# A change to a kernel

A Trainium2 kernel in Tile. Each change is traced through the code before it is run; then its result is given, and at the end why.

## The inputs

From the reference program:

~~~python
D_MODEL = 1024
BATCH = 1
SEQ = 2048
DEPTH = 1
MEM_LEN = 256
D_MIX = 2 * D_MODEL
EPS = 1e-6
ATT_HEADS = 8
ATT_KV_HEADS = 2
ATT_HEAD_DIM = 64
ATT_Q_W = ATT_HEADS * ATT_HEAD_DIM
ATT_KV_W = ATT_KV_HEADS * ATT_HEAD_DIM
WINDOW = 128
ATT_BLOCK = 128
ROPE_THETA = 500000.0
ROPE_DIM = ATT_HEAD_DIM // 4
SSD_HEADS = 16
SSD_HEAD_DIM = 64
SSD_WIDTH = SSD_HEADS * SSD_HEAD_DIM
SSD_GROUPS = 2
SSD_STATE = 128
SSD_CONV = 5
SSD_CHUNK = 128
SSD_XBC_W = SSD_WIDTH + 2 * SSD_GROUPS * SSD_STATE
SSD_DT_W = 2 * SSD_HEADS
XATT_HEADS = 4
XATT_HEAD_DIM = 128
XATT_W = XATT_HEADS * XATT_HEAD_DIM
D_FF = 4 * D_MODEL
IN_SPLITS = [ATT_Q_W, ATT_KV_W, ATT_KV_W, SSD_WIDTH, SSD_XBC_W, SSD_DT_W, XATT_W]
D_IN = ATT_Q_W + 2 * ATT_KV_W + SSD_WIDTH + SSD_XBC_W + SSD_DT_W + XATT_W
kernel_name = "hybrid_swa_ssd_memxattn_block"
_drawn_inputs = setup_inputs
def setup_inputs(seed: int = 0) -> dict:
    key = jax.random.key(seed)
    ks = jax.random.split(key, 24)
    nrm = lambda k, shape, fan_in: jax.random.normal(k, shape, jnp.float32) * (fan_in ** -0.5)
    gain = lambda k, n: 1.0 + 0.02 * jax.random.normal(k, (DEPTH, n), jnp.float32)
    dt0 = jnp.exp(jax.random.uniform(ks[10], (DEPTH, 2, SSD_HEADS), jnp.float32,
                                     minval=np.log(1e-3), maxval=np.log(1e-1)))
    dt_bias = dt0 + jnp.log(-jnp.expm1(-dt0))
    a_log = jnp.log(jax.random.uniform(ks[11], (DEPTH, 2, SSD_HEADS), jnp.float32,
                                       minval=1.0, maxval=16.0))
    return {
        "x": jax.random.normal(ks[0], (BATCH, SEQ, D_MODEL), jnp.float32),
        "mem": jax.random.normal(ks[1], (BATCH, MEM_LEN, D_MODEL), jnp.float32),
        "norm_mix_w": gain(ks[2], D_MODEL),
        "w_in": nrm(ks[3], (DEPTH, D_MODEL, D_IN), D_MODEL),
        "q_norm_w": gain(ks[4], ATT_HEAD_DIM),
        "k_norm_w": gain(ks[5], ATT_HEAD_DIM),
        "attn_sink": 0.5 * jax.random.normal(ks[6], (DEPTH, ATT_HEADS), jnp.float32),
        "conv_w": nrm(ks[7], (DEPTH, SSD_CONV, SSD_XBC_W), SSD_CONV),
        "conv_b": 0.02 * jax.random.normal(ks[8], (DEPTH, SSD_XBC_W), jnp.float32),
        "dt_bias_f": dt_bias[:, 0],
        "dt_bias_b": dt_bias[:, 1],
        "a_log_f": a_log[:, 0],
        "a_log_b": a_log[:, 1],
        "ssd_d": 1.0 + 0.1 * jax.random.normal(ks[9], (DEPTH, SSD_HEADS), jnp.float32),
        "ssd_norm_w": gain(ks[12], SSD_WIDTH),
        "mem_norm_w": gain(ks[13], D_MODEL),
        "w_mem_kv": nrm(ks[14], (DEPTH, D_MODEL, 2 * XATT_W), D_MODEL),
        "xq_norm_w": gain(ks[15], XATT_HEAD_DIM),
        "xk_norm_w": gain(ks[16], XATT_HEAD_DIM),
        "w_out": nrm(ks[17], (DEPTH, D_MIX, D_MODEL), D_MIX),
        "norm_mlp_w": gain(ks[18], D_MODEL),
        "w_mlp_up": nrm(ks[19], (DEPTH, D_MODEL, D_FF), D_MODEL),
        "w_mlp_down": nrm(ks[20], (DEPTH, D_FF, D_MODEL), D_FF),
    }
def setup_inputs(seed=0):
    import zlib
    import numpy as np
    out = dict(_drawn_inputs(seed))
    spreads = {}
    factors = {'norm_mix_w': 2.956,
     'q_norm_w': 8.0,
     'k_norm_w': 8.0,
     'attn_sink': 8.0,
     'conv_b': 2.95,
     'ssd_norm_w': 4.731,
     'mem_norm_w': 8.0,
     'xq_norm_w': 8.0,
     'xk_norm_w': 8.0,
     'norm_mlp_w': 3.536}
    for name, (base, spread) in spreads.items():
        noise = np.random.default_rng([zlib.crc32(name.encode()), seed]).standard_normal(out[name].shape)
        drawn = base * np.exp(spread * noise) if base else spread * noise
        out[name] = __import__('jax').numpy.asarray(drawn.astype(out[name].dtype))
    for name, factor in factors.items():
        out[name] = (out[name] * factor).astype(out[name].dtype)
    return out
~~~

## The kernel

This version passes the check below. Parts that the changes do not touch are left out, as marked.

~~~python
import heapq
import numpy as np
import concourse.bass as bass
import concourse.tile as tile
from concourse import mybir
from concourse.masks import make_identity
from concourse._compat import with_exitstack
F32 = mybir.dt.float32
F32R = mybir.dt.float32r
I32 = mybir.dt.int32
AF = mybir.ActivationFunctionType
ALU = mybir.AluOpType
AX = mybir.AxisListType
PSUM = bass.MemoryType.PSUM
DRAM = bass.MemoryType.DRAM
P = 128
D = 1024
T = 2048
NJ = T // P
KT = D // P
HALF = 1024
HJ = HALF // P
BLK = 512
NFF = 32
NCH = 4
ORDER = (1, 5, 6, 3, 7, 2, 4)
EPS = 1e-6
NEG = -1.0e30
NXC = 12
COLS = (("w_mix", 8), ("w_mem", 8), ("w_mlp", 8), ("w_ssd", 8), ("cw", 60), ("cb", 12), ("sd", 8), ("cos", 128), ("sin", 128))
ROWS = (("qw", 64), ("kw", 64), ("xqw", 128), ("xkw", 128), ("sink", 8), ("dtb", 32), ("al", 32))
NCOL, NROW = sum(n for _, n in COLS), sum(n for _, n in ROWS)
XST_W = 1280
CELL = 32
class View:
    def __init__(self, home, ap):
        self.home, self.ap = home, ap
        self.dtype = ap.dtype
    def __getitem__(self, k):
        return View(self.home, self.ap[k])
    def __getattr__(self, name):
        if name not in ("rearrange", "bitcast", "unsqueeze", "broadcast_to"):
            raise AttributeError(name)
        return lambda *a, **k: View(self.home, getattr(self.ap, name)(*a, **k))
    @property
    def shape(self):
        return self.ap.shape
    @property
    def psum(self):
        return isinstance(self.home, int)
# ... lines 51 to 53 left out
class Program:
    RAW = {"DVE": 130, "ACT": 250, "POOL": 105, "PE": 0, "SP": 0}
    LAT = {("PE", "ACT"): 200, ("PE", "DVE"): 200, ("PE", "POOL"): 225, ("ACT", "DVE"): 145, ("ACT", "PE"): 262,
# ... lines 57 to 72 left out
    def shape(self, n, dt):
        if (n, dt) not in self.blanks:
            self.blanks[n, dt] = self.blank.dram_tensor(f"blank{len(self.blanks)}", [P, n], dt, kind="Internal").ap()
        return self.blanks[n, dt]
    def use(self, region, n, dt, use):
# ... lines 78 to 81 left out
        def make():
            self.made[key] = self.pool.tile([P, n], dt, tag=region, name=f"{region}_{use}")
# ... lines 84 to 92 left out
    def psum(self):
        self.nvid += 1
        return View(self.nvid, self.bank0)
# ... lines 96 to 123 left out
        lo, hi = starts // cell, (starts + run - 1) // cell
# ... lines 125 to 129 left out
    def free(x):
        n = 1
        for d in (x.ap.ap if isinstance(x, View) else x.ap)[1:]:
            n *= d[1]
        return n
# ... lines 135 to 179 left out
        def dep(i, lat):
            if deps.get(i, -1) < lat:
                deps[i] = lat
# ... lines 183 to 311 left out
    def schedule(self):
        self.plan()
        order, bank, ops = self.order, self.bank, self.ops
        tiles = [self.ppool.tile([P, 512], F32, name=f"bank{b}", tag=f"bank{b}") for b in range(self.nbanks)]
        def fix(x):
            if not isinstance(x, View):
                return x
            t = tiles[bank[x.home]] if x.psum else self.made[x.home]
            ap = bass.AP(tensor=t.tensor, offset=x.ap.offset, ap=x.ap.ap)
            return ap if ap.dtype == x.dtype else ap.bitcast(x.dtype)
# ... lines 322 to 326 left out
    def __init__(self, prog, real, eng):
        self._p, self._r, self._e = prog, real, eng
    def __getattr__(self, name):
        fn = getattr(self._r, name)
        return lambda *a, **k: self._p.add(self._e, fn, name, a, k)
class Memory:
    def __init__(self, prog):
        self.prog, self.tags, self.count, self.uses, self.size = prog, {}, {}, {}, {}
    def use(self, region, dt, **tags):
        size = {t: -(-n // CELL) * CELL for t, (n, _) in tags.items()}
        total = sum(size[t] * b for t, (_, b) in tags.items())
        k = self.uses[region] = self.uses.get(region, -1) + 1
        self.size[region] = max(self.size.get(region, 0), total)
        v = self.prog.use(region, total, dt, k)
        at = 0
        for t, (_, b) in tags.items():
            self.tags[t] = (v, at, size[t], b, dt)
            self.count[t] = 0
            at += size[t] * b
    def tile(self, shape, dt, tag):
        v, at, n, k, held = self.tags[tag]
        i = self.count[tag]
        self.count[tag] += 1
        need = int(np.prod(shape[1:]))
        assert need <= n and dt == held, (tag, need, n, dt)
        at += (i % k) * n
        v = v[:shape[0], at:at + need]
        axes = "abcde"[:len(shape) - 1]
        if len(axes) > 1:
            v = v.rearrange("p (%s) -> p %s" % (" ".join(axes), " ".join(axes)), **dict(zip(axes, shape[1:])))
        return v
class Hybrid:
    def __init__(self, ctx, tc, a):
        self.ctx, self.tc, self.a = ctx, tc, a
        sb = ctx.enter_context(tc.tile_pool(name="sb", bufs=1))
        pp = ctx.enter_context(tc.tile_pool(name="pp", bufs=1, space=PSUM))
        self.nc = Program(tc, sb, pp, 8)
        self.mem = Memory(self.nc)
    def load(self, out, in_):
        return self.nc.sync.dma_start(out, in_)
    def store(self, out, in_):
        return self.nc.sync.dma_start(out, in_)
    def split(self, hi, lo, src, scale=None, pool=False):
        nc = self.nc
        if scale is None:
            nc.scalar.copy(hi, src)
            (nc.gpsimd if pool else nc.vector).tensor_tensor(lo, src, hi.bitcast(F32), ALU.subtract)
        else:
            nc.scalar.activation(hi, src, AF.Copy, scale=scale)
            nc.vector.scalar_tensor_tensor(lo, src, scale, hi.bitcast(F32), ALU.mult, ALU.subtract)
    def weights(self, pool, src, shape, pre="w", gp=False):
        nw = int(np.prod(shape))
        raw = pool.tile([P, 1024], F32, "raw" if pre == "w" else pre + "r")
        hi = pool.tile([P, 1024], F32R, pre + "h")
        lo = pool.tile([P, 1024], F32R, pre + "l")
        self.load(raw[:, :nw], src)
        self.split(hi[:, :nw], lo[:, :nw], raw[:, :nw], pool=gp)
        v = lambda t: t[:, :nw].rearrange("p (a b) -> p a b", a=shape[0])
        return v(hi), v(lo)
    def rsqrt(self, pool, v, n):
        nc = self.nc
        y = pool.tile([P, 32], F32, "nr_y")[:, :n]
        h = pool.tile([P, 32], F32, "nr_h")[:, :n]
        t = pool.tile([P, 32], F32, "nr_t")[:, :n]
        nc.vector.tensor_scalar(y.bitcast(I32), v.bitcast(I32), -0.5, 1597463007.0, ALU.mult, ALU.add)
        nc.vector.tensor_scalar(h, v, -0.5, None, ALU.mult)
        for _ in range(3):
            nc.vector.tensor_tensor(t, y, y, ALU.mult)
            nc.vector.tensor_tensor(t, t, h, ALU.mult)
            nc.vector.scalar_tensor_tensor(y, t, 1.5, y, ALU.add, ALU.mult)
        return y
    def ps(self):
        return self.nc.psum()
    def constants(self):
# ... lines 401 to 405 left out
        def c(name, shape):
            return self.mem.tile([P] + shape, F32, "c_" + name)
        self.ident = c("ident", [P])
# ... lines 409 to 424 left out
        cols, rows = c("cols", [NCOL]), c("rows", [NROW])
        self.load(cols, a["cols"])
        def cut(t, table, name, shape=None):
            at = sum(n for k, n in table[:[k for k, _ in table].index(name)])
            v = t[:, at:at + dict(table)[name]]
            return v.rearrange("p (a b) -> p a b", a=shape[0]) if shape else v
# ... lines 431 to 439 left out
        self.acs = c("acs", [NJ, 32])
# ... lines 441 to 451 left out
    def memory(self):
        m = self.mem
        m.use("small", F32, nr_y=(32, 3), nr_h=(32, 3), nr_t=(32, 3), nr_v=(32, 3), xmx=(32, 2), xsm=(32, 2),
              amx=(32, 3), ang=(32, 3), asm=(32, 3), aes=(32, 3), rm=(32, 1), s2=(32, 2))
    def memory1(self):
        m = self.mem
        for i, (h, l) in enumerate((("X0", "X1"), ("X2", "X3"))):
            m.use(h, F32R, **{f"xh{k}": (1024, 1) for k in range(4 * i, 4 * i + 4)})
            m.use(l, F32R, **{f"xl{k}": (1024, 1) for k in range(4 * i, 4 * i + 4)})
        m.use("W0", F32R, wh=(1024, 4))
        m.use("W1", F32R, wl=(1024, 4))
        m.use("A0", F32R, kmh=(1024, 1), kml=(1024, 1), xqh=(512, 1), xql=(512, 1), kt=(512, 1), ko=(512, 1))
        m.use("A1", F32R, qt=(1024, 1), qs=(1024, 1), mh=(512, 2), ml=(512, 2))
        m.use("B", F32, pre=(1030, 2), cacc=(1026, 2), stg=(1024, 2), tm=(512, 3), bbt=(256, 2))
        m.use("Z", F32, raw=(1024, 2), rrow=(1024, 1), vd=(160, 1), kk=(128, 1), rp_u=(128, 1))
        m.use("C", F32, state=(1024, 2), vm=(1024, 1), rp_w=(128, 1))
    def memory2(self):
# ... lines 469 to 472 left out
        m.use("Z", F32, zwr=(1024, 1), zraw=(512, 2), zrow=(512, 1), zt=(512, 2))
        m.use("A1", F32R, mv=(1024, 1), sr=(P, 1), sel=(P, 3), qs=(512, 2), kw=(768, 2))
        m.use("X2", F32, xb=(1536, 2), y=(512, 2))
        m.use("X3", F32, ap=(1536, 2), ysq=(512, 1), ao=(256, 2))
# ... lines 477 to 480 left out
    def memory3(self):
        m = self.mem
        for i, (h, l) in enumerate((("X0", "X1"), ("A0", "A1"), ("X2", "X3"), ("W0", "W1"))):
            m.use(h, F32R, **{f"woh{i}": (1024, 4)})
            m.use(l, F32R, **{f"wol{i}": (1024, 4)})
        m.use("Z", F32, raw=(1024, 3))
        m.use("B", F32, row=(1024, 4), xn=(1024, 3), ar=(512, 2))
        m.use("C", F32, mb=(512, 6))
        m.use("E", F32R, ms=(1024, 3))
        m.use("late", F32R, ah=(512, 4), al=(512, 4))
# ... lines 491 to 505 left out
    def scratch(self):
        dp = self.ctx.enter_context(self.tc.tile_pool(name="dram", bufs=1, space=DRAM))
        d = lambda name, shape, dt=F32: dp.tile(shape, dt, name=name, tag=name)
        self.r_d = d("r_d", [T])
        self.xbc_d = d("xbc_d", [NJ, P, NXC, P])
        self.xst_d = d("xst_d", [NJ, P, XST_W])
        self.v_d = d("v_d", [NJ, P, P])
        self.k_d = d("k_d", [P, 4, T])
        self.q_d = d("q_d", [NJ, P, 8 * P])
        self.row_d = d("row_d", [2, NJ, 2, 2, 8, 2, P])
        self.erow_d = d("erow_d", [NJ, 2, 2, 8, P])
        self.pb_d = d("pb_d", [NJ, P, D])
        self.z_d = d("z_d", [NJ, P, 8, P])
        self.mix_d = d("mix_d", [NJ, P, 16, P])
        self.x1_d = d("x1_d", [T, D])
        self.xc_d = d("xc_d", [2, 8, 2, 4, P, BLK])
    def bcast(self, ap, shape):
        return ap.unsqueeze(2).broadcast_to(shape)
    def over(self, ap, n):
        return ap.unsqueeze(1).broadcast_to([P, n, ap.shape[1]])
    def head_norm(self, pool, ps, nh, hd, r, w, out):
        nc = self.nc
        v3 = lambda t: t.rearrange("p (h d) -> p h d", h=nh)
        sq = pool.tile([P, 512], F32, "tm")[:, :nh * hd]
        nc.scalar.activation(sq, ps, AF.Square, scale=r)
        v = pool.tile([P, 16], F32, "nr_v")[:, :nh]
        nc.vector.reduce_sum(v, v3(sq), axis=AX.X)
        nc.vector.tensor_scalar(v, v, 1.0 / hd, EPS, ALU.mult, ALU.add)
        rs = self.rsqrt(pool, v, nh)
        nc.vector.tensor_scalar(rs, rs, r, None, ALU.mult)
        nc.vector.tensor_tensor(v3(out), v3(ps), self.over(w, nh), ALU.mult)
        nc.gpsimd.tensor_tensor(v3(out), v3(out), self.bcast(rs, [P, nh, hd]), ALU.mult)
    def rope(self, pool, t, nh, j):
        nc = self.nc
        tv = t.rearrange("p (h d) -> p h d", h=nh)
        pair = tv[:, :, 0:16].rearrange("p h (b e) -> p h b e", b=2)
        u = pool.tile([P, 8, 2, 8], F32, "rp_u")[:, :nh]
        w = pool.tile([P, 8, 2, 8], F32, "rp_w")[:, :nh]
        full = lambda x: x.unsqueeze(1).unsqueeze(1).broadcast_to([P, nh, 2, 8])
        nc.gpsimd.tensor_tensor(u, pair, full(self.cos[:, j, :]), ALU.mult)
        nc.gpsimd.tensor_tensor(w, pair, full(self.sin[:, j, :]), ALU.mult)
        nc.gpsimd.tensor_tensor(tv[:, :, 0:8], u[:, :, 0, :], w[:, :, 1, :], ALU.subtract)
        nc.gpsimd.tensor_tensor(tv[:, :, 8:16], u[:, :, 1, :], w[:, :, 0, :], ALU.add)
    def mm3(self, out, sh, sl, mh, ml, first, last):
        mm = self.nc.tensor.matmul
        mm(out, sh, mh, start=first, stop=False)
        mm(out, sh, ml, start=False, stop=False)
        mm(out, sl, mh, start=False, stop=last)
    def mem_kv(self, pool):
        nc, a = self.nc, self.a
        rm = self.mem.tile([P, 2], F32, "rm")
        for m in range(2):
            raw = pool.tile([P, 1024], F32, "stg")
            self.load(raw, a["mem"][m * P:(m + 1) * P, :])
            nc.scalar.activation(raw, raw, AF.Square, accum_out=rm[:, m:m + 1])
        nc.vector.tensor_scalar(rm, rm, 1.0 / D, EPS, ALU.mult, ALU.add)
        nc.vector.tensor_copy(rm, self.rsqrt(pool, rm, 2))
        self.kmh = pool.tile([P, 4, 256], F32R, "kmh")
        self.kml = pool.tile([P, 4, 256], F32R, "kml")
        self.vm = pool.tile([P, 2, 512], F32, "vm")
        ps = [[self.ps() for _ in range(2)] for _ in range(2)]
        for g in range(4):
            raw = pool.tile([P, BLK], F32, "stg")
            self.load(raw, a["mem_T"][g // 2][:, (g % 2) * BLK:(g % 2 + 1) * BLK])
            mh = pool.tile([P, BLK], F32R, "mh")
            ml = pool.tile([P, BLK], F32R, "ml")
            for kk in range(2):
                s = slice(kk * 256, (kk + 1) * 256)
                self.split(mh[:, s], ml[:, s], raw[:, s], self.w_mem[:, g * 2 + kk:g * 2 + kk + 1])
            for half in range(2):
                wh, wl = self.weights(pool, a["w_mem"][half, g], (2, 512))
# ... lines 577 to 581 left out
        for half in range(2):
            for m in range(2):
# ... lines 584 to 586 left out
                km = pool.tile([P, 512], F32, "tm")
# ... lines 588 to 593 left out
    def kv_products(self, pool, t0, tts, w, ps):
# ... lines 595 to 600 left out
        for k in range(KT):
# ... lines 602 to 605 left out
            if len(self.xh) <= k:
                raw = pool.tile([P, 1024], F32, rings[k])
                self.load(raw, a["xT"][k, :, t0:t0 + HALF])
                h = pool.tile([P, 1024], F32R, f"xh{k}")
                l = pool.tile([P, 1024], F32R, f"xl{k}")
# ... lines 611 to 616 left out
    def kv_park(self, pool, ps, tts):
        buf = pool.tile([P, D], F32, "state")
        for i, tt in enumerate(tts):
            v = buf[:, i * 288:(i + 1) * 288]
            self.nc.scalar.copy(v, ps[tt][:, :288])
            ps[tt] = v
    def x_square(self, pool, j):
        ring = "raw" if j < HJ else ("pre", "pre", "stg", "stg", "raw", "raw", "pre", "pre")[j - HJ]
        raw = pool.tile([P, 1024], F32, ring)
        self.load(raw, self.a["x"][j * P:(j + 1) * P, :])
        self.nc.scalar.activation(raw, raw, AF.Square, accum_out=self.r1[:, j:j + 1])
    def x_stats(self, pool, t0):
# ... lines 629 to 633 left out
        self.r_row = pool.tile([P, HALF], F32, "rrow")
        diag = pool.tile([P, HALF], F32, "vm" if t0 else "stg")
# ... lines 636 to 643 left out
    def xbc_col(self, pool, t0, c, w=None):
# ... lines 645 to 647 left out
        pre = pool.tile([P, 1030], F32, "pre")
# ... lines 649 to 669 left out
        acc = pool.tile([P, 1026], F32, "cacc")[:, :n]
# ... lines 671 to 688 left out
        st = pool.tile([P, 1024], F32, "stg")
# ... lines 690 to 698 left out
    def mid_tile(self, pool):
        nc = self.nc
        for b in range(2):
            src = pool.tile([P, 640], F32, "pre")
            self.load(src.rearrange("p (c t) -> p c t", c=5), self.xbc_d[HJ][:, b * 5:b * 5 + 5, :])
            dst = pool.tile([P, 640], F32, "stg")
            for c0, c1 in ((0, 4), (4, 5)):
                pt = self.ps()
                for c in range(c0, c1):
                    nc.tensor.transpose(pt[:, (c - c0) * P:(c - c0 + 1) * P], src[:, c * P:(c + 1) * P], self.ident)
                nc.scalar.copy(dst[:, c0 * P:c1 * P], pt[:, :(c1 - c0) * P])
            self.store(self.xst_d[HJ][:, b * 640:(b + 1) * 640], dst)
    def tm_weights(self, pool, src, ngroups, per, width, w):
        for g in range(ngroups):
            n = min(per, KT - g * per)
            wh, wl = self.weights(pool, src[g][:, :n * width], (n, width), gp=True)
            w += [(wh[:, i, :], wl[:, i, :]) for i in range(n)]
    def tm_product(self, ps, tt, w):
        s = slice(tt * P, (tt + 1) * P)
        for k in range(KT):
            self.mm3(ps, self.xh[k][:, s], self.xl[k][:, s], w[k][0], w[k][1], k == 0, k == KT - 1)
    def kvdt_tile(self, pool, t0, tt, ps):
# ... lines 721 to 723 left out
        vd = pool.tile([P, 160], F32, "vd")
        nc.scalar.activation(vd, ps[:, 128:288], AF.Copy, scale=r)
        self.store(self.v_d[j], vd[:, 0:P])
        nc.vector.tensor_tensor(self.dt[:, j, :], vd[:, P:160], self.dtb, ALU.add)
        kk = pool.tile([P, P], F32, "kk")
        self.head_norm(pool, ps[:, 0:P], 2, 64, r, self.kw, kk)
        self.rope(pool, kk, 2, j)
        kt = pool.tile([P, 2, 2, 2, 64], F32R, "kt")
        k3 = kk.rearrange("p (g d) -> p g d", g=2)
        for u in range(2):
            nc.scalar.copy(kt[:, :, 0, u, :], k3)
        for u in range(2):
            nc.vector.tensor_tensor(kt[:, :, 1, u, :], k3, kt[:, :, 0, 0, :].bitcast(F32), ALU.subtract)
        pt = self.ps()
        ktv = kt.bitcast(F32).rearrange("p g h u d -> p (g h) (u d)")
        for i in range(4):
            nc.tensor.transpose(pt[:, i * P:(i + 1) * P], ktv[:, i, :], self.ident)
        ko = pool.tile([P, 4, P], F32R, "ko")
        nc.scalar.copy(ko, pt.rearrange("p (i t) -> p i t", i=4))
        self.store(self.k_d[:, :, j * P:(j + 1) * P], ko.bitcast(F32))
    def dt_half(self, pool, t0):
        nc = self.nc
# ... lines 746 to 748 left out
        buf = pool.tile([P, 1024], F32, "stg")
# ... lines 750 to 764 left out
        pv = ps.rearrange("p (x j h) -> p x j h", x=2, j=HJ)
        acs = self.acs[:, js, :]
        for d, tri in ((0, self.triU), (1, self.triL)):
            nc.tensor.matmul(pv[:, 0, :, d * 16:d * 16 + 16], tri, e[:, :, d * 16:d * 16 + 16], start=True, stop=True)
        nc.tensor.matmul(pv[:, 1], self.ones, e, start=True, stop=True)
        nc.vector.tensor_copy(acs, pv[:, 0])
        nc.vector.tensor_tensor(q, pv[:, 1], acs, ALU.subtract)
        nc.scalar.activation(q, q, AF.Exp)
        nc.vector.tensor_tensor(self.wst[:, js, :], q, x, ALU.mult)
        nc.scalar.activation(self.dec[:, js, :], pv[:, 1], AF.Exp)
        nc.vector.tensor_scalar(p, x, 1e-37, None, ALU.max)
        nc.scalar.activation(p, p, AF.Ln)
        nc.vector.tensor_tensor(s, acs, p, ALU.subtract)
        for b in range(2):
            ab = acs[:, b * 4:b * 4 + 4, :].rearrange("p j (d g c u) -> p j d g c u", d=2, g=2, u=2)
            jj = slice(j0 + b * 4, j0 + b * 4 + 4)
            heads = [pool.tile([P, 4, 2, 2, 8], F32, "tm") for _ in range(2)]
            by_pair = pool.tile([P, 4, 2, 2, 2, 4], F32, "tm")
            for g in range(2):
                for v, t in zip((acs, s), heads):
                    nc.vector.tensor_copy(t[:, :, g], v[:, b * 4:b * 4 + 4, :].rearrange("p j (d g h) -> p j d g h", d=2, g=2)[:, :, :, g])
                for u in range(2):
                    nc.vector.tensor_copy(by_pair[:, :, g, u], ab[:, :, :, g, :, u])
            pt, pe = self.ps(), self.ps()
            for n, t in enumerate(heads):
                nc.tensor.transpose(pt[:, n * P:(n + 1) * P], t.rearrange("p j g d h -> p (j g d h)"), self.ident)
            nc.tensor.transpose(pe[:, :P], by_pair.rearrange("p j g u d c -> p (j g u d c)"), self.ident)
            hi, lo = pool.tile([P, 2 * P], F32R, "xqh"), pool.tile([P, 2 * P], F32R, "xql")
            er = pool.tile([P, P], F32, "tm")
            self.split(hi, lo, pt[:, :2 * P])
            nc.scalar.activation(er, pe[:, :P], AF.Exp)
            for i, t in enumerate((hi, lo)):
                for n in range(2):
                    self.store(self.row_d[n, jj, :, :, :, i, :].rearrange("j g d h t -> (j g d h) t"),
                               t[:, n * P:(n + 1) * P].bitcast(F32))
            self.store(self.erow_d[jj].rearrange("j g u x t -> (j g u x) t"), er)
    def q_tile(self, pool, t0, tt, w):
        nc = self.nc
        j = t0 // P + tt
        ps = self.ps()
        self.tm_product(ps, tt, w)
        q = pool.tile([P, 512], F32, "tm")
        self.head_norm(pool, ps, 8, 64, self.r1[:, j:j + 1], self.qw, q)
        self.rope(pool, q, 8, j)
        qt = pool.tile([P, 1024], F32R, "qt")
        qv = qt.rearrange("p (h x d) -> p h x d", h=8, x=2)
        q3 = q.rearrange("p (h d) -> p h d", h=8)
        self.split(qv[:, :, 0, :], qv[:, :, 1, :], q3)
        qs = pool.tile([P, 1024], F32R, "qs")
        for b in range(2):
            pt = self.ps()
            for i in range(4):
                h = b * 4 + i
                nc.tensor.transpose(pt[:, i * P:(i + 1) * P], qt[:, h * P:(h + 1) * P].bitcast(F32), self.ident)
            nc.scalar.copy(qs[:, b * BLK:(b + 1) * BLK], pt)
        self.store(self.q_d[j], qs.bitcast(F32))
    def xattn_tile(self, pool, t0, tt, w):
        nc = self.nc
# ... lines 823 to 826 left out
        q = pool.tile([P, 512], F32, "tm")
        self.head_norm(pool, ps, 4, P, self.r1[:, j:j + 1], self.xqw, q)
        pt = self.ps()
        for h in range(4):
            nc.tensor.transpose(pt[:, h * P:(h + 1) * P], q[:, h * P:(h + 1) * P], self.ident)
        qh = pool.tile([P, 512], F32R, "xqh")
        ql = pool.tile([P, 512], F32R, "xql")
        self.split(qh, ql, pt)
        mx = self.mem.tile([P, 4], F32, "xmx")
        sm = self.mem.tile([P, 4], F32, "xsm")
        pr = pool.tile([P, 1024], F32, "pre")
        for b in range(2):
            s2 = self.ps()
            for i in range(2):
                h = b * 2 + i
                s = slice(h * P, (h + 1) * P)
                self.mm3(s2[:, i * 256:(i + 1) * 256], qh[:, s], ql[:, s], self.kmh[:, h, :], self.kml[:, h, :],
                         True, True)
            nc.vector.reduce_max(mx[:, b * 2:b * 2 + 2], s2.rearrange("p (h m) -> p h m", h=2), axis=AX.X)
            nc.vector.tensor_scalar(mx[:, b * 2:b * 2 + 2], mx[:, b * 2:b * 2 + 2], -sc, None, ALU.mult)
# ... lines 847 to 853 left out
        pT = pool.tile([P, 1024], F32, "cacc")
        for m in range(2):
            pt = self.ps()
            for h in range(4):
                nc.tensor.transpose(pt[:, h * P:(h + 1) * P], pr[:, h * 256 + m * P:h * 256 + (m + 1) * P], self.ident)
            nc.scalar.copy(pT[:, m * 512:(m + 1) * 512], pt)
        po = self.ps()
        for h in range(4):
# ... lines 862 to 864 left out
        xo = pool.tile([P, 512], F32, "tm")
        nc.scalar.copy(xo, po)
        self.store(self.mix_d[j][:, 4:8, :], xo.rearrange("p (h t) -> p h t", h=4))
    def state_step(self, pool, j, d, xs, bt, tag):
        nc = self.nc
        hs = slice(d * 16, d * 16 + 16)
        xw = pool.tile([P, 1024], F32, tag)
        v3 = lambda t: t.rearrange("p (h d) -> p h d", d=64)
        nc.gpsimd.tensor_tensor(v3(xw), v3(xs), self.bcast(self.wst[:, j, hs], [P, 16, 64]), ALU.mult)
        new = pool.tile([P, D], F32, "state")
# ... lines 875 to 881 left out
    def back_chunk(self, pool, j):
        if j:
            xs = pool.tile([P, 1024], F32, "stg")
            self.load(xs, self.xst_d[j][:, 0:1024])
            bt = pool.tile([P, 256], F32, "bbt")
            self.load(bt, self.xst_d[j][:, 1024:1280])
        if j < NJ - 1:
            self.store(self.pb_d[j], self.sb)
        if j:
            self.state_step(pool, j, 1, xs, bt, "stg")
    def stage1(self):
# ... lines 893 to 897 left out
        self.sb = pool.tile([P, D], F32, "state")
# ... lines 899 to 941 left out
    def z_block(self, pool, b):
        nc, a = self.nc, self.a
        self.zxh, self.zxl = [], []
        for k in range(KT):
            raw = pool.tile([P, BLK], F32, "zraw")
            self.load(raw, a["xT"][k, :, b * BLK:(b + 1) * BLK])
            h = pool.tile([P, BLK], F32R, "zxh")
            l = pool.tile([P, BLK], F32R, "zxl")
# ... lines 950 to 952 left out
        self.z_row = pool.tile([P, BLK], F32, "zrow")
        self.load(self.z_row, self.r_d[b * BLK:(b + 1) * BLK].rearrange("(o n) -> o n", o=1).broadcast_to([P, BLK]))
    def z_first(self, pool):
        self.zxh, self.zxl = [h[:, :BLK] for h in self.xh], [l[:, :BLK] for l in self.xl]
        self.z_row = self.r_row[:, :BLK]
        for c in range(8):
            self.z_col(pool, 0, c, self.z_weights(pool, c, "w"), "tm")
    def z_weights(self, pool, c, pre="zw"):
        return self.weights(pool, self.a["w_z"][c], (KT, P), pre)
    def z_col(self, pool, b, c, w, out="zt"):
# ... lines 963 to 971 left out
        zt = pool.tile([P, BLK], F32, out)
        nc.vector.scalar_tensor_tensor(zt, ps, 0.5, row, ALU.mult, ALU.mult)
        self.store(self.z_d[b * 4:b * 4 + 4, :, c, :].rearrange("j p t -> p j t"), zt.rearrange("p (j t) -> p j t", j=4))
    def att_load(self, pool, j, kv):
        lo, hi = max(j - 1, 0), min(j + 1, NJ - 1)
        n = hi - lo + 1
        qs = pool.tile([P, 4, P], F32R, "qs")
        self.load(qs.bitcast(F32).rearrange("p h t -> p (h t)"), self.q_d[j][:, kv * BLK:(kv + 1) * BLK])
        kk = pool.tile([P, 2, 3 * P], F32R, "kw")
        self.load(kk[:, :, :n * P].bitcast(F32), self.k_d[:, kv * 2:kv * 2 + 2, lo * P:(hi + 1) * P])
        vv = pool.tile([P, 3, 64], F32, "vw")
        self.load(vv[:, :n, :], self.v_d[lo:hi + 1, :, kv * 64:kv * 64 + 64].rearrange("j t c -> t j c"))
        return n, lo - j + 1, qs, kk, vv
    def att_unit(self, pool, j, kv):
# ... lines 986 to 988 left out
        pr = pool.tile([P, 4, 3 * P], F32, "ap")[:, :, :w]
        mx = self.mem.tile([P, 4], F32, "amx")
        ng = self.mem.tile([P, 4], F32, "ang")
        sm = self.mem.tile([P, 4], F32, "asm")
        es = self.mem.tile([P, 4], F32, "aes")
        sk = self.sink[:, kv * 4:kv * 4 + 4]
        mask = self.mask[:, m0 * P:m0 * P + w]
        for i in range(4):
            ps = self.ps()[:, :w]
            nc.tensor.matmul(ps, qs[:, i, :], kk[:, 0, :w], start=True, stop=False)
            nc.tensor.matmul(ps, qs[:, i, :], kk[:, 1, :w], start=False, stop=True)
            nc.vector.tensor_tensor_reduce(pr[:, i, :], ps, mask, 1.0, NEG, ALU.add, ALU.max, mx[:, i:i + 1])
        nc.vector.tensor_tensor(mx, mx, sk, ALU.max)
        nc.vector.tensor_scalar(ng, mx, -1.0, None, ALU.mult)
        nc.vector.tensor_tensor(es, sk, mx, ALU.subtract)
        nc.scalar.activation(es, es, AF.Exp)
        for i in range(4):
# ... lines 1006 to 1010 left out
        pT = pool.tile([P, 3, 512], F32, "apT")
        for blk in range(n):
            pt = self.ps()
            for i in range(4):
                o = (i % 2) * 2 + i // 2
                nc.tensor.transpose(pt[:, o * P:(o + 1) * P], pr[:, i, blk * P:(blk + 1) * P], self.ident)
            nc.scalar.copy(pT[:, blk, :], pt)
        po = self.ps()
        for half in range(2):
# ... lines 1020 to 1022 left out
        ao = pool.tile([P, 256], F32, "ao")
        nc.scalar.copy(ao, po[:, :256])
        self.store(self.mix_d[j][:, kv * 2:kv * 2 + 2, :], ao.rearrange("p (c t) -> p c t", c=2))
    def ssd_load(self, pool, j):
        xb = pool.tile([P, NXC, P], F32, "xb")
        self.load(xb, self.xbc_d[j])
        xs = pool.tile([P, XST_W], F32, "xs")
        self.load(xs, self.xst_d[j])
        pb = pool.tile([P, D], F32, "pb")
        if j < NJ - 1:
            self.load(pb, self.pb_d[j])
        zj = pool.tile([P, 8, P], F32, "zj")
        self.load(zj, self.z_d[j])
        return xb, xs, pb, zj
    def ssd_unit(self, pool, j, g, ld):
        nc = self.nc
        if g == 0:
            ld.append(self.ssd_load(pool, j))
        hf = slice(g * 8, g * 8 + 8)
        t = lambda tag, n=1024: pool.tile([P, n], F32, tag)
        mv, sr = self.mv, self.sr
        for d in range(2):
            o = 64 * g + 32 * d
            self.load(mv[o:o + 2].bitcast(F32).rearrange("p (h t) -> p h t", h=8), self.row_d[0, j, g, d].rearrange("h l t -> l h t"))
            self.load(sr[o + 2:o + 18].bitcast(F32), self.row_d[1, j, g, d].rearrange("h l t -> (h l) t"))
        ee = t("ee")
        for u in range(2):
            self.load(ee[u * 64:u * 64 + 64], self.erow_d[j, g, u].rearrange("(o x) t -> o (x t)", o=1).broadcast_to([64, 1024]))
        ef, eb = ee[:, :BLK], ee[:, BLK:]
        xb, xs, pb, zj = ld[0]
        zg = zj[:, g * 4:g * 4 + 4, :].rearrange("p c t -> p (c t)")
# ... lines 1054 to 1057 left out
        pc = self.ps()
        nc.tensor.matmul(pc[:, :P], bT, cT, start=True, stop=True)
        fr, bk = t("fr"), t("bk")
        q4 = lambda x: x.rearrange("p (h l) -> p h l", h=4)
        ident, *masks = self.sel
        for q in range(2):
            s = slice(q * BLK, (q + 1) * BLK)
            for d, to in ((0, fr), (1, bk)):
                pp = self.ps()
                o = 64 * g + 32 * d
                nc.tensor.matmul(pp, sr[o:o + 18], mv[o:o + 18, s], start=True, stop=False)
                nc.tensor.matmul(pp, ident, self.over(masks[d], 4), start=False, stop=True)
                nc.scalar.activation(to[:, s], pp, AF.Exp)
            nc.gpsimd.tensor_tensor(fr[:, s], fr[:, s], bk[:, s], ALU.add)
            nc.vector.tensor_tensor(q4(fr[:, s]), q4(fr[:, s]), self.over(pc[:, :P], 4), ALU.mult)
        xw = t("xw", 512)
        v3 = lambda x: x.rearrange("p (h d) -> p h d", d=64)
        gs = slice(g * BLK, (g + 1) * BLK)
        nc.gpsimd.tensor_tensor(v3(xw), v3(xs[:, gs]), self.bcast(self.wst[:, j, hf], [P, 8, 64]), ALU.mult)
# ... lines 1077 to 1079 left out
        for c in range(4):
            o = slice(c * P, (c + 1) * P)
            i = slice(g * BLK + c * P, g * BLK + (c + 1) * P)
            if j:
                nc.tensor.matmul(pf[:, o], st[:, o], cT, start=True, stop=True)
            if j < NJ - 1:
                nc.tensor.matmul(pq[:, o], pb[:, i], cT, start=True, stop=True)
        pd = self.ps()
        for h in range(8):
            u, c = h % 2, h // 2
            nc.tensor.matmul(pd[u * 64:u * 64 + 64, c * P:(c + 1) * P], xs[:, g * BLK + h * 64:g * BLK + h * 64 + 64],
                             fr[:, h * P:(h + 1) * P], start=True, stop=True)
        pn = self.ps()
        if j < NJ - 1:
            nc.tensor.matmul(pn, xs[:, 1024 + g * P:1024 + (g + 1) * P], xw, start=True, stop=True)
        if j:
            nc.vector.tensor_tensor(ef, ef, pf, ALU.mult)
        if j < NJ - 1:
            nc.vector.tensor_tensor(eb, eb, pq, ALU.mult)
            new = pool.tile([P, BLK], F32, f"sf{g}")
            nc.gpsimd.tensor_tensor(v3(new), v3(st), self.bcast(self.dec[:, j, hf], [P, 8, 64]), ALU.mult)
            nc.vector.tensor_tensor(new, new, pn, ALU.add)
            self.sf[g] = new
        if 0 < j < NJ - 1:
            nc.gpsimd.tensor_tensor(ef, ef, eb, ALU.add)
        y = t("y", 512)
# ... lines 1106 to 1115 left out
        nc.gpsimd.tensor_tensor(sq[:, :P], sq[:, :P], sq[:, P:256], ALU.add)
        self.store(self.mix_d[j][:, 8 + g * 4:12 + g * 4, :], y3)
        pg = self.ps()
        nc.tensor.matmul(pg[:, 0:1], sq[:, :P], self.ones[:, 0:1], start=True, stop=True)
        nc.vector.tensor_copy(self.ssg[:, j, g:g + 1], pg[:, 0:1])
    def stage2(self):
# ... lines 1122 to 1124 left out
        self.mv, self.sr = pool.tile([P, 1024], F32R, "mv"), pool.tile([P, P], F32R, "sr")
        for t, raw, o in ((self.sr, pool.tile([P, P], F32, "cu"), 1024), (self.mv, pool.tile([P, 1024], F32, "fr"), 0)):
            self.load(raw, self.a["pick"][:, o:o + raw.shape[1]])
            nc.scalar.copy(t, raw)
        self.sel = [pool.tile([P, P], F32R, "sel") for _ in range(3)]
        for t, src in zip(self.sel, (self.ident, self.mask[:, :P], self.mask[:, 2 * P:])):
            nc.scalar.copy(t, src)
        self.sf = []
        for g in range(2):
            st = pool.tile([P, BLK], F32, f"sf{g}")
# ... lines 1135 to 1151 left out
    def out_weights(self, pool, k):
        raw = pool.tile([P, D], F32, "raw")
        hi = pool.tile([P, D], F32R, f"woh{k // 4}")
        lo = pool.tile([P, D], F32R, f"wol{k // 4}")
        self.load(raw, self.a["w_out"][k])
        self.split(hi, lo, raw, self.w_ssd[:, k - 8:k - 7] if k >= 8 else None)
        return hi, lo
    def out_pair(self, pool, tts, w, later):
# ... lines 1160 to 1162 left out
        for tt in tts:
            t = pool.tile([P, D], F32, "row")
            self.load(t, self.a["x"][tt * P:(tt + 1) * P, :])
            acc.append(t)
        for grp in range(4):
            a = []
            for tt in tts:
                raw = pool.tile([P, BLK], F32, "ar")
                hi = pool.tile([P, BLK], F32R, "ah")
                lo = pool.tile([P, BLK], F32R, "al")
# ... lines 1173 to 1203 left out
    def mid(self, pool, h, i, tts, acc):
        nc = self.nc
        s2 = self.mem.tile([P, 2], F32, "s2")
        xn = []
        for n, tt in enumerate(tts):
            self.store(self.x1_d[tt * P:(tt + 1) * P, :], acc[n])
            t = pool.tile([P, D], F32, "xn")
# ... lines 1211 to 1217 left out
        for kh in range(2):
            for n in range(2):
# ... lines 1220 to 1223 left out
                blk[kh, n] = pool.tile([P, BLK], F32, "mb")
# ... lines 1225 to 1227 left out
        tmp = [pool.tile([P, BLK], F32, "mb")]
        for m in ORDER:
            src = self.right(m, blk, tmp).rearrange("p (a k t) -> p a k t", a=2, k=2)
            st = pool.tile([P, 2, 2, 2, P], F32R, "ms")
# ... lines 1232 to 1286 left out
    def hilo(self, pool, src, tag):
        hi = pool.tile([P, 1024], F32R, tag + "h")
        lo = pool.tile([P, 1024], F32R, tag + "l")
        self.split(hi, lo, src)
        return hi, lo
    def weight_side(self, pool, w, side):
        raw, s = {}, {}
        order = ((0, 0), (1, 0), (1, 1), (0, 1)) if side == self.left else ((0, 0), (0, 1), (1, 1), (1, 0))
        for n, ij in enumerate(order):
            for p in range(2):
                t = pool.tile([P, 1024], F32, "wr0" if n < 2 else "wr1")
                self.load(t, w[ij[0], ij[1], p])
                raw.setdefault(p, {})[ij] = t
        for p in range(2):
            s[p] = [pool.tile([P, 1024], F32, "ws")]
        return lambda m, p: self.hilo(pool, side(m, raw[p], s[p]), "w")
    def mlp_up(self, pool, h, c):
        nc = self.nc
        u = {ij: pool.tile([P, 4, BLK], F32, f"u{n // 2}") for n, ij in enumerate(((0, 0), (1, 1), (0, 1), (1, 0)))}
        make = self.weight_side(pool, self.a["w_up"][c], self.left)
        def left(m, p):
            return [t.rearrange("p (f k m) -> p f k m", f=4, k=2) for t in make(m, p)]
        def right(m, p):
            x = pool.tile([P, 4, 2, 2, P], F32R, f"xr{p}")
            self.load(x.bitcast(F32).rearrange("p i h k t -> p i (h k t)"), self.xc_d[h, m, p].rearrange("i p c -> p i c"))
            return [[x[:, :, l, k, :] for k in range(2)] for l in range(2)]
        def evac(m, t, ps):
            to = {1: (0, 0), 2: (0, 0), 5: (1, 1), 7: (1, 1), 6: (0, 1), 3: (0, 1), 4: (1, 0)}[m]
            v = u[to][:, t, :]
            if m in (1, 5, 6):
                nc.scalar.copy(v, ps)
                return
            if m == 4:
                nc.scalar.activation(v, ps, AF.Relu)
            else:
                nc.vector.tensor_tensor(v, v, ps, ALU.add)
                nc.scalar.activation(v, v, AF.Relu)
            nc.scalar.activation(v, v, AF.Square)
        self.seven(left, right, evac)
        return u
    def mlp_down(self, pool, h, c, u, acc, out):
        nc = self.nc
        make = self.weight_side(pool, self.a["w_down"][c], self.right)
        s = [[pool.tile([P, 1024], F32, "us")] for _ in range(2)]
        a = [{(j, i): u[i, j].rearrange("p f t -> p (f t)")[:, p * 1024:(p + 1) * 1024] for i in range(2) for j in range(2)}
             for p in range(2)]
        def left(m, p):
            return [t.rearrange("p (k t m) -> p t k m", k=2, t=4) for t in self.hilo(pool, self.left(m, a[p], s[p]), "u")]
        def right(m, p):
            return [[t[:, k * BLK:(k + 1) * BLK] for k in range(2)] for t in make(m, p)]
        def evac(m, t, ps):
            i, j = {1: (0, 0), 2: (0, 0), 5: (1, 1), 7: (1, 1), 6: (0, 1), 3: (0, 1), 4: (1, 0)}[m]
            o = acc[i * 4 + t][:, j * BLK:(j + 1) * BLK]
            nc.vector.tensor_tensor(o, o, ps, ALU.add)
            if c == NCH - 1 and m in (2, 3, 7, 4):
                r = h * HALF + (i * 4 + t) * P
                self.store(out[r:r + P, j * BLK:(j + 1) * BLK], o)
        self.seven(left, right, evac)
    def stage3(self, out):
# ... lines 1346 to 1357 left out
        for _ in later:
            pass
        self.memory4()
        for h in range(2):
            acc = []
            for tt in range(HJ):
                t = pool.tile([P, D], F32, "acc")
# ... lines 1365 to 1370 left out
def hybrid_kernel(ctx, tc, a, out):
    k = Hybrid(ctx, tc, a)
    k.scratch()
    k.memory()
    k.stage1()
    k.stage2()
    k.stage3(out)
    k.nc.schedule()
def kernel(**inputs):
    import concourse.bacc as bacc
    from concourse.bass_utils import run_bass_kernel_spmd
    nc = bacc.Bacc("TRN2", target_bir_lowering=False, num_devices=1, dynamic_dma_scratch_size=1024)
    arrays, a = {}, {}
    for name, v in layouts(inputs).items():
        arrays[f"in_{name}_dram"] = v
        a[name] = nc.dram_tensor(f"in_{name}_dram", v.shape, mybir.dt.from_np(v.dtype), kind="ExternalInput").ap()
    out = nc.dram_tensor("out_0_dram", (T, D), F32, kind="ExternalOutput").ap()
# ... lines 1388 to 1391 left out
def layouts(inp):
# ... lines 1393 to 1399 left out
    o["mem_T"] = c(mem.T.reshape(2, 4, P, 256).transpose(0, 2, 1, 3)).reshape(2, P, 1024)
    rows = [f[n][0] for n in ("q_norm_w", "k_norm_w", "xq_norm_w", "xk_norm_w", "attn_sink", "dt_bias_f", "dt_bias_b",
                              "a_log_f", "a_log_b")]
    o["rows"] = np.concatenate(rows)
    w = f["w_in"][0]
    cols = np.cumsum([0, 512, 128, 128, 1024, 1536, 32, 512])
    sec = [w[:, cols[i]:cols[i + 1]] for i in range(7)]
    def stationary(m):
        n = m.shape[1] // P
        return c(m.reshape(KT, P, n, P).transpose(2, 1, 0, 3)).reshape(n, P, KT * P)
    def moving(m, per):
        k, n = m.shape[0] // P, m.shape[1]
        g = -(-k // per)
        z = np.zeros((g * per, P, n), m.dtype)
        z[:k] = m.reshape(k, P, n)
        return c(z.reshape(g, per, P, n).transpose(0, 2, 1, 3)).reshape(g, P, per * n)
# ... lines 1416 to 1425 left out
    o["w_up"] = c(up.transpose(4, 5, 0, 1, 3, 6, 2, 7)).reshape(NCH, 2, 2, 2, P, 1024)
    down = f["w_mlp_down"][0].reshape(NCH, 2, 2, 2, P, 2, BLK)
    o["w_down"] = c(down.transpose(0, 1, 5, 2, 4, 3, 6)).reshape(NCH, 2, 2, 2, P, 1024)
    pick = np.zeros((4, 32, 1024 + P), np.float32)
    pick[:, :2, 1024:] = 1.0
    for h in range(8):
        pick[:, 2 + 2 * h:4 + 2 * h, h * P:(h + 1) * P] = -1.0
    o["pick"] = pick.reshape(P, 1024 + P)
    inv = np.power(np.float32(500000.0), -np.arange(0, 16, 2, dtype=np.float32) / np.float32(16))
    ang = (np.arange(T, dtype=np.float32)[:, None] * inv[None, :].astype(np.float32)).astype(np.float32)
    tab = lambda t: c(t.astype(np.float32).reshape(NJ, P, 8).transpose(1, 0, 2))
    cols = [f[n][0].reshape(8, P).T for n in ("norm_mix_w", "mem_norm_w", "norm_mlp_w", "ssd_norm_w")]
    cols += [f["conv_w"][0].T.reshape(NXC, P, 5).transpose(1, 0, 2), f["conv_b"][0].reshape(NXC, P).T,
# ... lines 1439 to 1442 left out
~~~

## The check

Each version is built for the chip and then run in the instruction-level simulator with its race detector on. The run must end, and the outputs must be finite and agree with the reference within bounds. A version can fail by a data race, a semaphore race, a deadlock, NaN or inf, wrong values, a read of memory that it has not written, or a refusal by the build. The simulator fills memory that was never written with NaN and refuses most reads of bytes that still belong to an earlier tile. Tile gives a tile its slot at its first write; tiles of one tag take their slots in the order in which the code first writes them, while other ready work may be reordered; a deadlock over slots is found when the kernel is built.

## Change 1, to the kernel above

~~~diff
--- before.py
+++ after.py
@@ -512,7 +512,8 @@
         self.v_d = d("v_d", [NJ, P, P])
         self.k_d = d("k_d", [P, 4, T])
         self.q_d = d("q_d", [NJ, P, 8 * P])
-        self.row_d = d("row_d", [2, NJ, 2, 2, 8, 2, P])
+        self.row_d = d("row_d", [NJ, 2, 2, 8, 2, P])
+        self.srow_d = d("srow_d", [NJ, 2, 2, 8, 3, P])
         self.erow_d = d("erow_d", [NJ, 2, 2, 8, P])
         self.pb_d = d("pb_d", [NJ, P, D])
         self.z_d = d("z_d", [NJ, P, 8, P])
@@ -775,13 +776,15 @@
         nc.vector.tensor_scalar(p, x, 1e-37, None, ALU.max)
         nc.scalar.activation(p, p, AF.Ln)
         nc.vector.tensor_tensor(s, acs, p, ALU.subtract)
+        nc.vector.tensor_tensor(e, acs, s, ALU.subtract)
+        nc.vector.tensor_tensor(e, e, p, ALU.subtract)
         for b in range(2):
             ab = acs[:, b * 4:b * 4 + 4, :].rearrange("p j (d g c u) -> p j d g c u", d=2, g=2, u=2)
             jj = slice(j0 + b * 4, j0 + b * 4 + 4)
-            heads = [pool.tile([P, 4, 2, 2, 8], F32, "tm") for _ in range(2)]
+            heads = [pool.tile([P, 4, 2, 2, 8], F32, "tm") for _ in range(3)]
             by_pair = pool.tile([P, 4, 2, 2, 2, 4], F32, "tm")
             for g in range(2):
-                for v, t in zip((acs, s), heads):
+                for v, t in zip((acs, s, e), heads):
                     nc.vector.tensor_copy(t[:, :, g], v[:, b * 4:b * 4 + 4, :].rearrange("p j (d g h) -> p j d g h", d=2, g=2)[:, :, :, g])
                 for u in range(2):
                     nc.vector.tensor_copy(by_pair[:, :, g, u], ab[:, :, :, g, :, u])
@@ -789,14 +792,15 @@
             for n, t in enumerate(heads):
                 nc.tensor.transpose(pt[:, n * P:(n + 1) * P], t.rearrange("p j g d h -> p (j g d h)"), self.ident)
             nc.tensor.transpose(pe[:, :P], by_pair.rearrange("p j g u d c -> p (j g u d c)"), self.ident)
-            hi, lo = pool.tile([P, 2 * P], F32R, "xqh"), pool.tile([P, 2 * P], F32R, "xql")
+            hi, lo = pool.tile([P, 3 * P], F32R, "xqh"), pool.tile([P, 2 * P], F32R, "xql")
             er = pool.tile([P, P], F32, "tm")
-            self.split(hi, lo, pt[:, :2 * P])
+            nc.scalar.copy(hi, pt[:, :3 * P])
+            nc.vector.tensor_tensor(lo, pt[:, :2 * P], hi[:, :2 * P].bitcast(F32), ALU.subtract)
             nc.scalar.activation(er, pe[:, :P], AF.Exp)
-            for i, t in enumerate((hi, lo)):
-                for n in range(2):
-                    self.store(self.row_d[n, jj, :, :, :, i, :].rearrange("j g d h t -> (j g d h) t"),
-                               t[:, n * P:(n + 1) * P].bitcast(F32))
+            rows = lambda t, i: t[jj, :, :, :, i, :].rearrange("j g d h t -> (j g d h) t")
+            for at, n, t in ((self.row_d, 0, hi[:, :P]), (self.row_d, 1, lo[:, :P]), (self.srow_d, 0, hi[:, P:2 * P]),
+                             (self.srow_d, 1, lo[:, P:]), (self.srow_d, 2, hi[:, 2 * P:])):
+                self.store(rows(at, n), t.bitcast(F32))
             self.store(self.erow_d[jj].rearrange("j g u x t -> (j g u x) t"), er)
     def q_tile(self, pool, t0, tt, w):
         nc = self.nc
@@ -1043,8 +1047,8 @@
         mv, sr = self.mv, self.sr
         for d in range(2):
             o = 64 * g + 32 * d
-            self.load(mv[o:o + 2].bitcast(F32).rearrange("p (h t) -> p h t", h=8), self.row_d[0, j, g, d].rearrange("h l t -> l h t"))
-            self.load(sr[o + 2:o + 18].bitcast(F32), self.row_d[1, j, g, d].rearrange("h l t -> (h l) t"))
+            self.load(mv[o:o + 2].bitcast(F32).rearrange("p (h t) -> p h t", h=8), self.row_d[j, g, d].rearrange("h l t -> l h t"))
+            self.load(sr[o + 2:o + 26].bitcast(F32), self.srow_d[j, g, d].rearrange("h l t -> (h l) t"))
         ee = t("ee")
         for u in range(2):
             self.load(ee[u * 64:u * 64 + 64], self.erow_d[j, g, u].rearrange("(o x) t -> o (x t)", o=1).broadcast_to([64, 1024]))
@@ -1065,7 +1069,7 @@
             for d, to in ((0, fr), (1, bk)):
                 pp = self.ps()
                 o = 64 * g + 32 * d
-                nc.tensor.matmul(pp, sr[o:o + 18], mv[o:o + 18, s], start=True, stop=False)
+                nc.tensor.matmul(pp, sr[o:o + 26], mv[o:o + 26, s], start=True, stop=False)
                 nc.tensor.matmul(pp, ident, self.over(masks[d], 4), start=False, stop=True)
                 nc.scalar.activation(to[:, s], pp, AF.Exp)
             nc.gpsimd.tensor_tensor(fr[:, s], fr[:, s], bk[:, s], ALU.add)
@@ -1429,7 +1433,7 @@
     pick = np.zeros((4, 32, 1024 + P), np.float32)
     pick[:, :2, 1024:] = 1.0
     for h in range(8):
-        pick[:, 2 + 2 * h:4 + 2 * h, h * P:(h + 1) * P] = -1.0
+        pick[:, 2 + 3 * h:5 + 3 * h, h * P:(h + 1) * P] = -1.0
     o["pick"] = pick.reshape(P, 1024 + P)
     inv = np.power(np.float32(500000.0), -np.arange(0, 16, 2, dtype=np.float32) / np.float32(16))
     ang = (np.arange(T, dtype=np.float32)[:, None] * inv[None, :].astype(np.float32)).astype(np.float32)
~~~

### Trace

1. The diff, hunk by hunk.
 - `scratch`: `row_d` loses its leading axis of 2 and becomes `[NJ, 2, 2, 8, 2, P]`; new DRAM tile `srow_d` is `[NJ, 2, 2, 8, 3, P]`.
 - `dt_half`, vector lines: `e` is overwritten with `acs - s`, then with `e - p`.
 - `dt_half`, loop: `heads` grows from 2 to 3 tiles of tag "tm"; the `zip` gains `e`.
 - `dt_half`, evacuation: `hi` (tag "xqh") is 3P wide, `lo` stays 2P; `split` is written out as a scalar copy and a vector subtract; five stores replace four.
 - `ssd_unit`: `mv` loads from `row_d[j, g, d]`, `sr[o + 2:o + 26]` from `srow_d`; the matmul contracts 26 rows instead of 18.
 - `layouts`: `pick` has -1 in three rows per head.

2. DRAM shapes and indices. `rows(t, i)` takes `t[jj, :, :, :, i, :]`, which has axes j, g, d, h, t: 4*2*2*8 = 128 rows of 128. The h stride is 2P in `row_d` and 3P in `srow_d`; the strides of d, g and j are each the stride of the next inner axis times its count, so the four axes merge. Rows 0 and 1 of `row_d` come from `hi[:, :P]` and `lo[:, :P]`; rows 0, 1, 2 of `srow_d` from `hi[:, P:2 * P]`, `lo[:, P:]` (P wide, since `lo` is 2P) and `hi[:, 2 * P:]`. Each slot is written under the new names before stage2 reads it. `hybrid_kernel` calls `stage1` before `stage2`; the DRAM tiles' ordering goes through the same stores and loads of whole tiles. No index leaves its array.

3. The arithmetic meant by `e`. `s = acs - p` rounded; `e = (acs - s) - p` is its rounding residue, so s + e stands for acs - p. In the product, `sr` rows 0 and 1 hold ones against the `mv` rows of acs hi and lo, and the 24 following rows carry s hi, s lo and e against -1. The exponent is acs_t - (s + e). The sign is right.
 Does `e` still have a reader after the overwrite? The printed readers are the `triU`/`triL` and `ones` matmuls, earlier in the code. The allocation of e, p, q, s inside `buf` is left out; `buf` is 1024 wide and each half takes 8*32 = 256, which leaves room for four separate quarters. Whether they are separate cannot be read, and no finding rests on it.

4. `sr` and `pick` rows. The largest `o` is 64 + 32 = 96; `sr[98:122]` lies within 128 partitions. In `pick`, h = 7 writes rows 23 to 25, below 32, so the 26 rows of `mv` are all written: 0 and 1 by the load, 2 to 25 by `pick`. Row starts are 0, 32, 64, 96, the row-group starts that the Trainium skill gives for tile positions, and 26 rows stay in one strip. These operands are legal.

5. PSUM and widths. `pt` takes three transposes at columns 0, 128 and 256, 384 of the 512 in one bank. `hi` needs 384; "xqh" is `xqh=(512, 1)`, so `assert need <= n` holds. The vector subtract has one PSUM input, `pt`, and one SBUF input, `hi`; the rule of at most one PSUM tensor input is kept.

6. The "tm" ring. `memory1` gives `tm=(512, 3)`. `Memory.tile` does `at += (i % k) * n`: it hands out a slice at slot i mod 3 of one fixed region and has no release of its own. Let the count be c on entering a trip of `for b in range(2)`.
 Before the change: heads at c and c+1, by_pair at c+2, three distinct slots; `er` at c+3 reuses slot c%3, heads[0]. Its write `nc.scalar.activation(er, ...)` follows the transposes in the code, so an ordered reuse.
 After: heads at c, c+1, c+2 and `by_pair` at c+3, so (c+3) % 3 = c % 3. Is heads[0] still needed when `by_pair` is written? The writes stand in `for g in range(2)`, and the transpose of heads[0] comes after that loop. So yes.

7. Which bytes collide? heads[0] is `[P, 4, 2, 2, 8]`: j stride 32, g stride 16, d 8, h 1; 128 elements from the slot's start. `by_pair` is `[P, 4, 2, 2, 2, 4]`: j 32, g 16, u 8, d 4, c 1; also 128 elements from the same start.
 Trip g = 0: `t[:, :, 0]` of heads[0] fills offsets j*32 + 0..15 with acs; then `by_pair[:, :, 0, 0]` fills j*32 + 0..7 and `by_pair[:, :, 0, 1]` j*32 + 8..15. All of it is overwritten.
 Trip g = 1: the same at j*32 + 16..31. After the loop heads[0] holds `by_pair` and nothing else. Both b trips do this, in both halves.

8. Does anything refuse or reorder this? Both are views of one region tile, written in full, so there is no unwritten byte and no earlier tile. The copies are all on the vector engine, with program order heads then by_pair on the same cells; how `add` records dependences is partly left out, but honouring code order is what gives the overwrite. A schedule that transposed heads[0] before the by_pair copies would contradict the code's order. The transposes then read one settled content. This is not a race but a lost value.

9. What goes out. Position (d, h) of the transposed acs block now reads `by_pair` at (u, d', c) with 8u + 4d' + c = 8d + h, that is u = d, d' = h // 4, c = h % 4, and within the group the head is 2c + u. Worked out: (d=0, h=0) gets its own head 0; (0, 1) gets head 2; (0, 4) gets the backward sums of head 0; (1, 0) gets the forward sums of head 1. `row_d` carries these, while `srow_d` from heads[1] and heads[2] stays right. `er` uses slot (c+4) % 3, heads[1], after its transpose, which closes that reuse.

10. Size of the error. In `ssd_unit` the exponent is acs of the wrong head or direction at t, minus s of the right one, plus a mask that is applied only off the triangle. Rightly matched, an inclusive cumulative sum of negative terms gives acs_t - acs_s <= 0 on the kept side.
 The pair (0, 4) now takes a backward sum at t against the forward s. At t = s = 127 the backward sum is about one step, near 0, while the forward sum is the whole chunk. `a_log` gives rates 1 to 16. The dt projection has spread near 3 because `norm_mix_w` is multiplied by 2.956; with biases about -7 to -2.3 the mean dt is of order 0.1 to 0.5. A chunk of 128 then sums to roughly 10 to several hundred, for many heads above 100.
 So the exponent reaches plus several hundred less a log term, over 16 chunks and many mismatched heads. Above about 88, `nc.scalar.activation(to[:, s], pp, AF.Exp)` gives inf in fp32. `fr` then carries inf through the multiply by `pc` and into the `pd` matmul, where signs mix to inf or NaN.

11. Weighing. One fault is certain on every schedule: four simultaneously needed tiles in the three-slot "tm" ring. No build rule or race is met from the printed lines, and the rest of the change is sound. Wrong values follow at once, and with these inputs the wrong exponents should overflow in Exp before any comparison of finite outputs. The forecast is a failure with inf or NaN; finite wrong values are the alternative if the chunk sums stay small.

Verdict before the run: it produces NaN or inf (chance of passing: 3 in 100).

### Result

The version produced NaN or inf.

~~~text
NonfiniteError: dt.float32@bank7_84_set:[[512, 128], [1, 512]]_acted has 2240 nonfinite elements, 3.41796875%
~~~

## Trying a fix

Steps 6 and 7 found it: `by_pair` takes the slot of heads[0] in `tm=(512, 3)`. Step 10's overflow fits the 2240 nonfinite elements in `bank7_84_set`. A repair must keep four 128-column blocks alive; one 512-column slot holds all three heads without enlarging region B.

~~~diff
--- before.py
+++ after.py
@@ -782,5 +782,6 @@
             ab = acs[:, b * 4:b * 4 + 4, :].rearrange("p j (d g c u) -> p j d g c u", d=2, g=2, u=2)
             jj = slice(j0 + b * 4, j0 + b * 4 + 4)
-            heads = [pool.tile([P, 4, 2, 2, 8], F32, "tm") for _ in range(3)]
+            packed = pool.tile([P, 3 * P], F32, "tm")
+            heads = [packed[:, n * P:(n + 1) * P].rearrange("p (j g d h) -> p j g d h", j=4, g=2, d=2) for n in range(3)]
             by_pair = pool.tile([P, 4, 2, 2, 2, 4], F32, "tm")
             for g in range(2):
~~~

The packed heads need 384 of 512 columns, so `packed`, `by_pair` and `er` take three distinct slots in each trip, and every transpose reads its own block. No region grows. The views keep the former strides. The remaining risk is the left-out layout of `buf`: if `e` shared a quarter with `s` or `p`, the residue lines would spoil it, a fault the first one could have hidden. Four quarters of 256 columns make that unlikely. Chance of passing: 88 in 100.

The patched version passed the check.

The run confirms that the rotation of "tm" was the fault, within this check; the patched version was not run on a chip. The patch cures it: `packed`, `by_pair` and `er` take three slots in each trip, and every line of the arithmetic that the change added stays. No region grows. That `e` has its own quarter of `buf` remains a guess at left-out lines, though the run showed no harm from it. The try's "must keep four 128-column blocks alive" is too strict: copying into `by_pair` only after the transpose of `heads[0]` would also save that block; the patch keeps the code's order instead.

## Why change 1 failed

The rule is the modulo in the code: `Memory.tile` places a tile at `at += (i % k) * n`, so tiles of a tag that are needed together may not outnumber k, which `tm=(512, 3)` sets to three. The kernel before the change drew two heads, `by_pair`, then `er`, and `er` came back to `heads[0]` only after its transpose. A chip following the same program order would store the same wrong rows (not run).

The trace in hindsight. The forecast was right. Steps 6 and 7 decided it, and step 9's mapping recounts correctly; only (0, 0) and (1, 7) of the 16 (d, h) rows keep their own head and direction.

Step 2 is false in "stores and loads of whole tiles": `t[jj, :, :, :, i, :]` and `self.row_d[j, g, d]` are slices, and the order between them rests on left-out code.

Step 10's size, "10 to several hundred", is an estimate, and the mask and triangle constants it uses are left out. The nonfinite activation output fits some exponents overflowing, though the message does not name the Exp. Step 3's doubt about `e` overlapping its neighbours rested on unseen lines; the patched version keeps the `e` lines and passes. The trace named no second fault, and the run showed none.

To carry over. When a change adds a draw from a tag whose slots rotate by count, list the tiles of that tag that must be live together and compare their number with the slot count. If the draw that wraps is written before the earlier tile's last read, that value is lost in plain program order.
